# Rescheduling the decode-sample steps and the quad stores and reloads across the up/down product slots

A Trainium2 kernel in raw Bass, reviewed for correctness before it was run.

## The reference

~~~python
import math
import jax, jax.numpy as jnp
from jax import lax
import numpy as np
D_MODEL = 1024
BATCH = 1
SEQ = 2048
DEPTH = 1
DEC_BATCH = 8
DEC_SEQ = 4
PAST_LEN = 16384
PAGE_SIZE = 128
HG_WIDTH = D_MODEL // 2
HG_DK = 128
HG_DV = 128
HG_HEADS = HG_WIDTH // HG_DK
HG_CHUNK = 64
CM_WIDTH = D_MODEL - HG_WIDTH
CM_GROUPS = 4
CM_GROUP_DIM = CM_WIDTH // CM_GROUPS
CM_CHUNK = 128
IN_WIDTH = 4 * HG_WIDTH + 2 * CM_WIDTH
N_MEM = 256
X_HEADS = 4
X_HEAD_DIM = D_MODEL // X_HEADS
D_FF = 4 * D_MODEL
EPS = 1e-6
kernel_name = "hybrid_hgrn2_gmlp_memxattn_step"
def rmsnorm(x, g):
    xf = x.astype(jnp.float32)
    y = xf * lax.rsqrt(jnp.mean(xf * xf, axis=-1, keepdims=True) + EPS)
    return (y * g.astype(jnp.float32)).astype(x.dtype)
def layernorm(x, g, b):
    xf = x.astype(jnp.float32)
    mu = jnp.mean(xf, axis=-1, keepdims=True)
    var = jnp.mean(jnp.square(xf - mu), axis=-1, keepdims=True)
    y = (xf - mu) * lax.rsqrt(var + EPS)
    return (y * g.astype(jnp.float32) + b.astype(jnp.float32)).astype(x.dtype)
def hgrn2_chunk(S, inp):
    q, k, logf, v = inp
    C = q.shape[1]
    b = jnp.cumsum(logf, axis=1)
    causal = jnp.tril(jnp.ones((C, C), dtype=bool))
    diff = b[:, :, None] - b[:, None, :]
    decay = jnp.exp(jnp.where(causal[None, :, :, None, None], diff, -jnp.inf))
    A = jnp.einsum('bthk,bshk,btshk->bhts', q, k, decay)
    o = (jnp.einsum('bhts,bshv->bthv', A, v)
         + jnp.einsum('bthk,bhkv->bthv', q * jnp.exp(b), S))
    b_last = b[:, -1]
    k_dec = k * jnp.exp(b_last[:, None] - b)
    S_new = jnp.exp(b_last)[..., None] * S + jnp.einsum('bshk,bshv->bhkv', k_dec, v)
    return S_new, o
def hgrn2_scan(S0, q, k, logf, v):
    B, L = q.shape[0], q.shape[1]
    C = min(HG_CHUNK, L)
    n = L // C
    def to_chunks(a):
        return jnp.moveaxis(a.reshape(B, n, C, HG_HEADS, a.shape[-1]), 1, 0)
    S_last, o = lax.scan(hgrn2_chunk, S0, (to_chunks(q), to_chunks(k), to_chunks(logf), to_chunks(v)))
    o = jnp.moveaxis(o, 0, 1).reshape(B, L, HG_HEADS, HG_DV)
    return S_last, o
def chunk_gmlp(u, vn, w_s, b_s):
    B, L, _ = u.shape
    T = min(CM_CHUNK, L)
    n = L // T
    uu = u.reshape(B, n, T, CM_GROUPS, CM_GROUP_DIM)
    vv = vn.reshape(B, n, T, CM_GROUPS, CM_GROUP_DIM)
    wm = jnp.where(jnp.tril(jnp.ones((T, T), dtype=bool))[None], w_s[:, :T, :T], 0.0).astype(vn.dtype)
    mixed = jnp.einsum('gts,bnsgc->bntgc', wm, vv) + b_s[:, :T].T.astype(vn.dtype)[None, None, :, :, None]
    return (uu * mixed).reshape(B, L, CM_WIDTH)
def decoder_layer(x, S0, mem_k, mem_v, lb, g_mix, w_in, hg_norm_g, ln_v_g, ln_v_b, w_s, b_s,
                  w_out, g_cross, w_cq, w_co, g_mlp, w_up, w_down):
    B, L, _ = x.shape
    hn = rmsnorm(x, g_mix)
    z = hn @ w_in
    zq, zf, zi, zg, zu, zv = jnp.split(
        z, [HG_WIDTH, 2 * HG_WIDTH, 3 * HG_WIDTH, 4 * HG_WIDTH, 4 * HG_WIDTH + CM_WIDTH], axis=-1)
    hs = (B, L, HG_HEADS, HG_DK)
    zf32 = zf.astype(jnp.float32).reshape(hs)
    q = jax.nn.silu(zq.astype(jnp.float32)).reshape(hs)
    f = lb + (1.0 - lb) * jax.nn.sigmoid(zf32)
    logf = jnp.log(f)
    k = (1.0 - lb) * jax.nn.sigmoid(-zf32)
    v = zi.astype(jnp.float32).reshape(B, L, HG_HEADS, HG_DV)
    S_new, o = hgrn2_scan(S0.astype(jnp.float32), q, k, logf, v)
    o = o * lax.rsqrt(jnp.mean(o * o, axis=-1, keepdims=True) + EPS) * hg_norm_g.astype(jnp.float32).reshape(HG_HEADS, HG_DV)
    o_hg = (o.reshape(B, L, HG_WIDTH) * jax.nn.sigmoid(zg.astype(jnp.float32))).astype(x.dtype)
    u = jax.nn.gelu(zu)
    vn = layernorm(jax.nn.gelu(zv), ln_v_g, ln_v_b)
    o_cm = chunk_gmlp(u, vn, w_s, b_s)
    x = x + jnp.concatenate([o_hg, o_cm], axis=-1) @ w_out
    hq = (rmsnorm(x, g_cross) @ w_cq).reshape(B, L, X_HEADS, X_HEAD_DIM)
    s = jnp.einsum('blhd,bmhd->bhlm', hq.astype(jnp.float32), mem_k.astype(jnp.float32)) * (X_HEAD_DIM ** -0.5)
    p = jax.nn.softmax(s, axis=-1).astype(x.dtype)
    ca = jnp.einsum('bhlm,bmhd->blhd', p, mem_v.astype(x.dtype)).reshape(B, L, D_MODEL)
    x = x + ca @ w_co
    hm = rmsnorm(x, g_mlp) @ w_up
    x = x + jnp.square(jax.nn.relu(hm)) @ w_down
    return x, S_new, vn
def setup_inputs(seed: int = 0) -> dict:
    key = jax.random.key(seed)
    ks = jax.random.split(key, 32)
    def nrm(k, shape, scale):
        return jax.random.normal(k, shape, jnp.float32) * scale
    def gain(k, shape):
        return 1.0 + 0.02 * jax.random.normal(k, shape, jnp.float32)
    return {
        "x_prompt": nrm(ks[0], (BATCH, SEQ, D_MODEL), 1.0),
        "x_sample": nrm(ks[1], (DEC_BATCH, DEC_SEQ, D_MODEL), 1.0),
        "mem_prompt": nrm(ks[2], (BATCH, N_MEM, D_MODEL), 1.0),
        "state_hgrn": nrm(ks[3], (DEPTH, DEC_BATCH, HG_HEADS, HG_DK, HG_DV), 0.3),
        "cache_mem_k": nrm(ks[4], (DEPTH, DEC_BATCH, N_MEM, X_HEADS, X_HEAD_DIM), 1.0),
        "cache_mem_v": nrm(ks[5], (DEPTH, DEC_BATCH, N_MEM, X_HEADS, X_HEAD_DIM), 1.0),
        "lb_param": nrm(ks[6], (DEPTH + 1, HG_WIDTH), 0.5),
        "g_mix": gain(ks[7], (DEPTH, D_MODEL)),
        "w_in": nrm(ks[8], (DEPTH, D_MODEL, IN_WIDTH), D_MODEL ** -0.5),
        "hg_norm_g": gain(ks[9], (DEPTH, HG_WIDTH)),
        "ln_v_g": gain(ks[10], (DEPTH, CM_WIDTH)),
        "ln_v_b": nrm(ks[11], (DEPTH, CM_WIDTH), 0.02),
        "w_s": nrm(ks[12], (DEPTH, CM_GROUPS, CM_CHUNK, CM_CHUNK), CM_CHUNK ** -0.5),
        "b_s": gain(ks[13], (DEPTH, CM_GROUPS, CM_CHUNK)),
        "w_out": nrm(ks[14], (DEPTH, D_MODEL, D_MODEL), D_MODEL ** -0.5),
        "g_cross": gain(ks[15], (DEPTH, D_MODEL)),
        "g_mem": gain(ks[16], (DEPTH, D_MODEL)),
        "w_cq": nrm(ks[17], (DEPTH, D_MODEL, D_MODEL), D_MODEL ** -0.5),
        "w_ck": nrm(ks[18], (DEPTH, D_MODEL, D_MODEL), D_MODEL ** -0.5),
        "w_cv": nrm(ks[19], (DEPTH, D_MODEL, D_MODEL), D_MODEL ** -0.5),
        "w_co": nrm(ks[20], (DEPTH, D_MODEL, D_MODEL), D_MODEL ** -0.5),
        "g_mlp": gain(ks[21], (DEPTH, D_MODEL)),
        "w_up": nrm(ks[22], (DEPTH, D_MODEL, D_FF), D_MODEL ** -0.5),
        "w_down": nrm(ks[23], (DEPTH, D_FF, D_MODEL), D_FF ** -0.5),
        "g_final": gain(ks[24], (D_MODEL,)),
    }
def reference(x_prompt, x_sample, mem_prompt, state_hgrn, cache_mem_k, cache_mem_v,
              lb_param, g_mix, w_in, hg_norm_g, ln_v_g, ln_v_b, w_s, b_s, w_out,
              g_cross, g_mem, w_cq, w_ck, w_cv, w_co, g_mlp, w_up, w_down, g_final):
    lb_all = jnp.cumsum(jax.nn.softmax(lb_param.astype(jnp.float32), axis=0), axis=0)
    xp, xs = x_prompt, x_sample
    S_p_list, S_s_list, mk_list, mv_list, cmv_list = [], [], [], [], []
    for l in range(DEPTH):
        lb = lb_all[l].reshape(HG_HEADS, HG_DK)
        mem_n = rmsnorm(mem_prompt, g_mem[l])
        mk = (mem_n @ w_ck[l]).reshape(BATCH if False else mem_prompt.shape[0], N_MEM, X_HEADS, X_HEAD_DIM)
        mv = (mem_n @ w_cv[l]).reshape(mem_prompt.shape[0], N_MEM, X_HEADS, X_HEAD_DIM)
        S0_p = jnp.zeros((xp.shape[0], HG_HEADS, HG_DK, HG_DV), jnp.float32)
        xp, S_p, _ = decoder_layer(xp, S0_p, mk, mv, lb, g_mix[l], w_in[l], hg_norm_g[l], ln_v_g[l], ln_v_b[l],
                                   w_s[l], b_s[l], w_out[l], g_cross[l], w_cq[l], w_co[l], g_mlp[l], w_up[l], w_down[l])
        xs, S_s, vn_s = decoder_layer(xs, state_hgrn[l], cache_mem_k[l], cache_mem_v[l], lb, g_mix[l], w_in[l],
                                      hg_norm_g[l], ln_v_g[l], ln_v_b[l], w_s[l], b_s[l], w_out[l], g_cross[l],
                                      w_cq[l], w_co[l], g_mlp[l], w_up[l], w_down[l])
        S_p_list.append(S_p.astype(state_hgrn.dtype))
        S_s_list.append(S_s.astype(state_hgrn.dtype))
        mk_list.append(mk.astype(cache_mem_k.dtype))
        mv_list.append(mv.astype(cache_mem_v.dtype))
        cmv_list.append(vn_s)
    y_prompt = rmsnorm(xp, g_final)
    y_sample = rmsnorm(xs, g_final)
    state_hgrn_prompt = jnp.stack(S_p_list)
    state_hgrn_sample = jnp.stack(S_s_list)
    mem_k_prompt = jnp.stack(mk_list)
    mem_v_prompt = jnp.stack(mv_list)
    cm_v_sample = jnp.stack(cmv_list)
    return (y_prompt, y_sample, state_hgrn_prompt, state_hgrn_sample, mem_k_prompt, mem_v_prompt, cm_v_sample)
_drawn_inputs = setup_inputs
def setup_inputs(seed=0):
    import zlib
    import numpy as np
    out = dict(_drawn_inputs(seed))
    spreads = {}
    factors = {'hg_norm_g': 8.0,
     'ln_v_g': 7.622,
     'ln_v_b': 7.611,
     'b_s': 6.128,
     'g_cross': 8.0,
     'g_mem': 2.848,
     'g_mlp': 3.258,
     'g_final': 8.174}
    for name, (base, spread) in spreads.items():
        noise = np.random.default_rng([zlib.crc32(name.encode()), seed]).standard_normal(out[name].shape)
        drawn = base * np.exp(spread * noise) if base else spread * noise
        out[name] = __import__('jax').numpy.asarray(drawn.astype(out[name].dtype))
    for name, factor in factors.items():
        out[name] = (out[name] * factor).astype(out[name].dtype)
    return out
~~~

## The kernel before

This version passed the check below.

Parts that the change does not touch are left out, as marked.

~~~python
import concourse.bass as bass
from concourse import mybir
from contextlib import ExitStack
F32 = mybir.dt.float32
F32R = mybir.dt.float32r
ACT = mybir.ActivationFunctionType
ALU = mybir.AluOpType
AX = mybir.AxisListType
P = 128
D = 1024
KD = D // P
SEQ = 2048
BT = 512
NB = SEQ // BT
TT = BT // P
HG = 512
H = 4
FF = 4096
NM = 256
MT = NM // P
XD = 256
DB, DS = 8, 4
NS = DB * DS
EPS = 1e-6
RING = 8
RAW = 4
LEVELS = 8
GROUP = 32
GROUP_LEVELS = 6
UNITS = TT * 2
ATT_SCALE = XD ** -0.5
BLOCKS = ("first", "second", "third", "last")
BIG = ("up0", "up1", "down0", "down1")
GU = 4
NQ = 7
KQ = 4
SLOTS = GU * NQ
TOTAL = len(BIG) * SLOTS
W_TILES = {"mem": 4 * KD, **{b: 12 * KD for b in BLOCKS}, **{b: SLOTS * KQ for b in BIG}}
SETS = 2 * GU * KQ
QUAD = ((0, 0), (1, 1), (0, 1), (1, 0))
CHAIN = (0, 1, 2, 2, 1, 0, 3)
FRESH = (0, 1, 5)
RAW_OF = (0, None, 0, None, 2, 1, 3)
W_FROM = (("w", 0, 0), ("t", 0), ("t", 1), ("w", 1, 1), ("t", 2), ("w", 1, 0), ("t", 3))
FOLD0, FOLD1 = 8 * KD, 12 * KD
GROUPS = 12
ROWS_AT = {4: 1, 6: 0}
STORES = (6, 6, 2, 2)
WARM = 20
SWAP = 4
FILL = (5, 3, 2, 3, 2, 4, 3, 2)
FILLERS = (29, 56)
FILLER_HI = {"zq": range(29, 33), "kt": range(33, 36), 0: range(36, 40), 1: range(40, 44), 2: range(44, 46), 3: range(46, 48),
             4: range(48, 50), 5: range(50, 52), 6: range(52, 56)}
FILLER_TURN = {30: 0, 33: 1, 36: 2}
SG = NS + DS
SLV = 3
KV = 3
S_WEIGHTS = ([("zqf", "w_in", 0, 0), ("zig", "w_in", 0, D), ("zuv", "w_in", 0, 2 * D), ("wo", "w_out", 0, 0),
              ("cq", "w_cq", 0, 0), ("co", "w_co", 0, 0)]
             + [(f"up{j}", "w_up", 0, j * D) for j in range(4)] + [(f"dn{j}", "w_down", j * D, 0) for j in range(4)])
S_ORDER = [name for name, *_ in S_WEIGHTS]
V_GROUPS = ((0, 1, 2), (3, 4, 5), (6, 7))
PE_STEPS = (["n1", "zqf", "zt", "zig", "lv", "kt", "zuv", "o", "mix", "st0", "st1", "ot", "wo", "n2", "cq", "qt"]
            + [s for p in range(DB // 2) for s in (f"kt{2 * p}", f"kt{2 * p + 1}", f"sc{p}")]
            + ["pt", "pv0", "pv1", "pv2", "cat", "co", "n3"] + [s for j in range(4) for s in (f"up{j}", f"ht{j}")]
            + [f"dn{j}" for j in range(4)])
ACT_STEPS = (["rstd_n1", "sig", "logf", "decays", "gate", "kd_rows", "zv_gelu", "zu_gelu", "rstd_ln", "o_rows", "rstd_o",
              "rstd_n2"]
             + [s for p in range(DB // 2) for s in (f"kts{2 * p}_0", f"kts{2 * p + 1}_0", f"s_rows{p}")]
             + ["p_exp", "pt_0", "ca0", "rstd_n3", "rstd_y"])
DVE_STEPS = (["var_n1", "xn1", "xt1", "zfq", "qq", "args", "scaled", "zig_rows", "att", "zuv_rows", "var_ln", "vn", "qe",
              "var_o", "mixed_cm", "mixed", "vm", "new0", "new1", "xt_ot", "x_wo", "var_n2", "xn2", "xt2", "q_rows",
              "qt_cols"]
             + [f"kts{r}_1" for r in range(DB)] + ["max", "p_rows", "pt_1", "ca1", "ca2", "xt_ca", "x_co", "var_n3", "xn3",
                                                   "xt3"]
             + [s for j in range(4) for s in (f"sq{j}", f"hts{j}")] + [f"x_dn{j}" for j in range(4)] + ["var_y", "y"])
PHASES = ("mem",) + BLOCKS + BIG
SAMPLE_STEPS = ([("first", e) for e in range(1, 7)] + [("second", e) for e in range(1, 8)]
                + [("third", e) for e in range(1, 8)] + [("last", e) for e in range(1, 7)])
SAMPLE_AT = dict(zip((n for n in range(4, TOTAL) if n % NQ in (0, 4) and n % SLOTS), SAMPLE_STEPS))
SAMPLE_LOADS = {0: ("first", 0), **SAMPLE_AT}
SAMPLE_BEFORE = {n - 1: key for n, key in SAMPLE_AT.items() if key in (("first", 2), ("first", 5), ("second", 7))}
def before(per, phase):
    return sum(per[p] for p in PHASES[:PHASES.index(phase)])
class Event:
    def __init__(self, sem, step=1, prime=0, block=0, big=0, up=None, down=None, **per):
        self.sem, self.step, self.prime = sem, step, prime
        groups = {**{p: block for p in BLOCKS}, **{p: big for p in BIG}}
        if up is not None:
            groups.update({p: up for p in BIG[:2]})
        if down is not None:
            groups.update({p: down for p in BIG[2:]})
        self.names = {"mem": 0, **groups, **per}
        assert tuple(self.names) == PHASES
        self.per = {k: v if isinstance(v, int) else len(v) for k, v in self.names.items()}
    def at(self, pos, i):
        if isinstance(i, (str, tuple)):
            i = self.names[pos].index(i)
        return (i + (before(self.per, pos) + 1)) * self.step + self.prime
class Links:
    def __init__(self, sem):
        self.sem, self.n = sem, 0
    def next(self):
        self.n += 1
        return self.n
def block_jobs(pos):
    norm3 = [(0, ("n3", c)) for c in range(2)] if pos != "first" else []
    jobs = [(1, "zf")] + norm3 + [(0, "zi"), (1, "zq"), (1, "kt"), (0, "zv"), (0, "zg")]
    for u in range(UNITS):
        h = 1 if u < SWAP else 0
        jobs += {6: [(1, "zu")], 7: [(1, "otu")]}.get(u, []) + [(h, ("out", u))]
        jobs += [(1, "mix")] if u == 6 else []
    jobs += [(1, ("wo", 0)), (0, "oto"), (1, ("n2", 0)), (0, ("wo", 1))]
# ... lines 116 to 120 left out
def product_of(n):
    g, i = divmod(n % SLOTS, NQ)
    return BIG[n // SLOTS], ("x", g, i)
def big_jobs(pos):
    jobs = [((n + 1) % 2, ("x", n // NQ, n % NQ)) for n in range(SLOTS)]
    return jobs[:1] + [(0, ("n3", c)) for c in range(2)] + jobs[1:] if pos == "up0" else jobs
def fold_order():
# ... lines 128 to 141 left out
def weight_tiles(job):
    name = job if isinstance(job, str) else job[0]
    if name in ("zf", "zq", "zi", "zg", "zv", "zu", "wo", "sc", "co", "ck", "cv"):
        return KD
    return KQ if name == "x" else 0
class Steps:
    def __init__(self, sem, names):
# ... lines 149 to 153 left out
class Jobs:
    def __init__(self):
        self.lists = {"mem": mem_jobs(), **{b: block_jobs(b) for b in BLOCKS}, **{b: big_jobs(b) for b in BIG}}
        self.of, self.counts = {}, {}
        for phase, jobs in self.lists.items():
            tiles = done = 0
            uses = [0, 0]
            for h, job in jobs:
# ... lines 162 to 164 left out
                tiles += n
                done += not n and job != "mix"
            assert tiles == W_TILES[phase], (phase, tiles)
            self.counts[phase] = (uses[0], uses[1], tiles, done)
    def per(self, i):
        return {phase: self.counts[phase][i] for phase in PHASES}
def program(nc, I, O):
    jobs = Jobs()
    ctx = ExitStack()
    def sb(name, shape, dt=F32, stack=ctx):
        return stack.enter_context(nc.sbuf_tensor(name, shape, dt))
    def sem(name):
        return ctx.enter_context(nc.semaphore(name))
    def event(name, **per):
        return Event(sem(name), **per)
    w_pairs = nc.dram_tensor("w_pairs", [W_TILES["first"] * P, 2 * 512], F32).ap()
    w_sums = nc.dram_tensor("w_sums", [SETS * P, 4 * 512], F32).ap()
    x_rows_h = nc.dram_tensor("x_rows_h", [SEQ, D], F32).ap()
    xt_h = nc.dram_tensor("xt_h", [2 * 4 * P, 4 * 512], F32).ap()
    ht_h = nc.dram_tensor("ht_h", [2 * GU * 4 * P, 4 * 512], F32).ap()
    with ctx:
# ... lines 186 to 217 left out
        with ExitStack() as z:
            raws = [sb(f"raws{i}", [P, KQ, BT], F32, z) for i in range(4)]
        a_hi = sb("a_hi", [P, KD, BT], F32R)
        a_lo = sb("a_lo", [P, KD, BT], F32R)
# ... lines 222 to 258 left out
        with ExitStack() as z:
            pair1 = [sb(n, [P, KQ, BT], F32R, z) for n in ("pair1_hi", "pair1_lo")]
            quad_a, quad_b = (sb(f"quad{i}", [P, 4, 512], F32, z) for i in (0, 1))
            with ExitStack() as y:
                pair0_lo = sb("pair0_lo", [P, KQ, BT], F32R, y)
                sb("below_pair0_hi", [P, 4 * D], F32, y)
                pair0_hi = sb("pair0_hi", [P, KQ, BT], F32R, y)
            relu = sb("relu", [P, 4, BT], F32, z)
            xn = sb("xn", [P, TT, D], F32, z)
            nx = [sb(f"nx{i}", [P, D], F32, z) for i in range(2)]
        with ExitStack() as z:
            sb("below_sum1", [P, 2 * D], F32, z)
            sum1 = sb("sum1", [P, KQ, BT], F32, z)
            sb("below_sum0", [P, 4 * D], F32, z)
            sum0 = sb("sum0", [P, KQ, BT], F32, z)
# ... lines 274 to 358 left out
        half = [ctx.enter_context(nc.psum_tensor(f"half{i}", [P, 4, 512], F32)) for i in range(2)]
# ... lines 360 to 454 left out
        SQ = slice(0, NS)
# ... lines 456 to 550 left out
        def _(sp):
# ... lines 552 to 586 left out
            def load_folded(pos, i0):
                if pos == "first" and i0 == FOLD0:
                    for i in range(FOLD0 - RAW, FOLD0):
                        sp.wait_ge(w_split.sem, w_split.at(pos, i))
                        store_pair(i)
                    for m, n in zip(m_stored, STORES):
                        sp.wait_ge(m.sem, m.at("mem", n - 1))
                if pos != "first":
# ... lines 595 to 657 left out
            def block_loads(pos, row, last):
# ... lines 659 to 682 left out
                load_gain(I["g_mlp"][0:1, :])
                if not last:
                    load_nx(0, row + BT)
                    load_nx(1, row + BT)
                load_folded(pos, 10 * KD)
                for t in (2, 3) if not last else ():
                    sp.wait_ge(xn_ready.sem, xn_ready.at(pos, ("n1", t - 2)))
                    load_nx(t, row + BT)
                load_folded(pos, 11 * KD)
            def load_set(c):
                g, k = divmod(c % (SETS // 2), KQ)
                w = I["w_up"][0][:, g * 1024:g * 1024 + 1024] if c < SETS // 2 else I["w_down"][0][g * 1024:g * 1024 + 1024, :]
                sp.dma_start(w_in_raw[c % 2][:].rearrange("p (h a) c -> p h (a c)", h=2),
                             w.rearrange("(h k p) c -> p h k c", h=2, k=KQ)[:, :, k, :]).then_inc(w_set_in[c % 2].sem, 16)
            sets_begun = [0]
            def next_set():
                c = sets_begun[0]
                sets_begun[0] += 1
                if 0 < c <= SETS:
                    sp.wait_ge(comb_ready.sem, comb_ready.at("second", c - 1))
                    sp.dma_start(w_sums[(c - 1) * P:c * P, :], w_comb[:].rearrange("p a c -> p (a c)")
                                 ).then_inc(comb_out.sem, 16)
                if c < SETS:
                    load_set(c)
            def big_tile(a, g, i, k):
                kind, *at = W_FROM[i]
                if kind == "t":
                    c = (a // 2) * (SETS // 2) + g * KQ + k
                    return w_sums[c * P:c * P + P, at[0] * 512:at[0] * 512 + 512]
                r, c = at[0] * 512 + k * P, at[1] * 512
                if a < 2:
                    return I["w_up"][0][r:r + P, g * 1024 + c:g * 1024 + c + 512]
                return I["w_down"][0][g * 1024 + r:g * 1024 + r + P, c:c + 512]
            def load_big(a):
                pos = BIG[a]
                for n in range(SLOTS):
                    for k in range(KQ):
                        if a or n:
                            load_tile(a, n, k)
                        for back in (3, 4):
                            key = SAMPLE_LOADS.get(a * SLOTS + n - back)
                            if key:
                                sample_piece(*key, (back - 3) * KQ + k)
            def load_tile(a, n, k):
                t = n * KQ + k
                s = t % RAW
                sp.wait_ge(w_split.sem, w_split.at(BIG[a], t) - RAW)
                sp.dma_start(w_raw[:, s, :], big_tile(a, *divmod(n, NQ), k)).then_inc(w_in[s].sem, 16)
            def load_product(name, k):
                _, w, row, col = S_WEIGHTS[S_ORDER.index(name)]
                sp.dma_start(w_s[k // 4][:, k % 4, :], I[w][0][row + P * k:row + P * k + P, col:col + D]
                             ).then_inc(w_s_in[k // 4], 16)
            def load_kv(kind, r, t):
                b, _ = kv_loads(kind, r)
                sp.dma_start(kv[b][:, t, :], I["cache_mem_" + kind][0, r, t * P:t * P + P].rearrange("p h d -> p (h d)")
                             ).then_inc(kv_in[b], 16)
            def load_gain_s(name):
                sp.dma_start(gain_s[:], I[name][0:1, :].broadcast_to([NS, D])).then_inc(gain_s_in, 16)
            def sample_consts(n):
                with nc.allow_non_contiguous_dma(reason="small constants"):
                    if n < H:
                        sp.dma_start(own[head_rows(n), :], I["c_own"]).then_inc(s_consts_in, 16)
                        sp.dma_start(masks_s[head_rows(n)], I["c_masks_s"]).then_inc(s_consts_in, 16)
                    elif n == H:
                        sp.dma_start(tri_own[:], I["c_tri_own"]).then_inc(s_consts_in, 16)
                    elif n <= H + 2 * DB:
                        r, part = divmod(n - H - 1, 2)
# ... lines 750 to 753 left out
                        if part == 1:
                            sp.dma_start(b4[rows, :], I["b_s"][0, :, 0:DS].rearrange("g t -> t g")
                                         ).then_inc(s_consts_in, 16)
            def sample_piece(pos, e, i):
                if pos == "first":
                    if e == 0:
# ... lines 760 to 797 left out
                if pos == "third":
# ... lines 799 to 806 left out
                    if 4 <= e:
                        if i == 0:
                            sp.wait_ge(*step("co" if e == 4 else f"up{e - 5}"))
                        load_product(f"up{e - 4}", i)
                if pos == "last" and 1 <= e <= 4:
                    if i == 0:
# ... lines 813 to 817 left out
            for b in range(1, NB):
                block_loads(BLOCKS[b], b * BT, b == NB - 1)
            for k in range(KQ):
                load_tile(0, 0, k)
            sp.wait_ge(*done("last", ("sc", 1)))
# ... lines 823 to 827 left out
            sp.dma_start(O[2][0, 0].rearrange("h k v -> k h v"), state[:]).then_inc(s_out, 16)
            for a in range(len(BIG)):
                load_big(a)
                if a == 0:
# ... lines 832 to 846 left out
        def _(pool):
# ... lines 848 to 860 left out
            for s in range(RING):
                pool.sem_inc(w_stored[s].sem, 16)
            first, after = FILLERS
            sums_from = 1 + FOLD0 - (after - first)
            with pool.Fori(0, first // RING) as g:
                for k in range(RING):
# ... lines 867 to 869 left out
            for i in range(first // RING * RING, first):
                split(0, i % RING, i // RING * RING, i // RING * RING, 0)
            for i in range(first, after):
                if i in FILLER_TURN:
                    pool.wait_ge(scaled_ready.sem, scaled_ready.at("first", FILLER_TURN[i]))
                pool.wait_ge(filler_hi, i - first + 1)
                nc.gpsimd.tensor_tensor(w_lo[:, i % RING, :], w_raw[:, i % RAW, :], w_hi[:, i % RING, :].bitcast(F32),
                                        ALU.subtract).then_inc(w_split.sem, 1)
            with pool.Fori(0, (FOLD0 - after) // RING) as g:
                for k in range(RING):
                    split(g, k, after, after, after - first)
            for c in range(SETS):
                w, t = w_in_raw[c % 2], w_comb
# ... lines 883 to 890 left out
                nc.gpsimd.tensor_tensor(t[:, 3, :], w[:, 2, :], t[:, 1, :], ALU.subtract).then_inc(comb_ready.sem, 1)
            with pool.Fori(0, len(BIG) * SLOTS * KQ // RING) as g:
                for k in range(RING):
                    if k % 2 == 0:
# ... lines 895 to 898 left out
        def _(pe):
            pe.sem_inc(w_used.sem, RING)
            for h in range(2):
                pe.sem_inc(evacuated[h].sem, 1)
            def begin(pos, job, needs=(), back=1):
                h, use, *_ = jobs.of[pos, job]
                last = {h: use - back}
                for j in needs:
                    hj, uj, *_ = jobs.of[pos, j]
                    last[hj] = max(last.get(hj, uj), uj)
                for hj, uj in sorted(last.items()):
                    pe.wait_ge(evacuated[hj].sem, evacuated[hj].at(pos, uj))
                return half[h]
            def gemm(pos, job, kind, hi, lo, tiles=4, needs=(), ks=range(KD), turns=None, after=None):
                tiles_in, t0 = weight_tiles(job), jobs.of[pos, job][2]
                ks = list(ks)[:tiles_in]
                turns = range(tiles_in) if turns is None else turns
                ps = begin(pos, job, needs) if turns[0] == 0 and after is None else out_of(pos, job)
                for i in turns:
# ... lines 918 to 927 left out
                    for j in range(tiles):
                        if i == 0 and after is not None:
                            if j == 0:
                                pe.wait_ge(lo_half_ready.sem, lo_half_ready.at(pos, after))
                            if j == 2:
                                pe.wait_ge(*out(pos, after))
                        c = slice(j * P, j * P + P)
                        if kind == "T":
# ... lines 936 to 943 left out
                    m.then_inc(w_used.sem, 1)
            def transposes(pos, job, tiles, needs=(), back=1, bank0=0):
                ps = begin(pos, job, needs, back)
                for i, t in enumerate(tiles):
# ... lines 948 to 1378 left out
        def _(act):
# ... lines 1380 to 1563 left out
            def block_scalar(pos, b, last):
# ... lines 1565 to 1668 left out
                for g in range(2):
                    for t in range(TT):
                        exps(g, t)
                    if g == 0:
                        if not last:
                            n1_squares(pos, 0)
                        round_hi(pos, ("pt", g), b_hi[:, 0:4, :], out_of(pos, ("pt", g))[:])
# ... lines 1676 to 1709 left out
            def operand_high(n):
                i, unit = n % NQ, n // NQ
                act.wait_ge(*product_done(n - 2))
                if i in (1, 2, 3, 4):
# ... lines 1714 to 1719 left out
            def weights_high(n, half):
                pos, t = BIG[n // SLOTS], n % SLOTS * KQ + 2 * half
                for i in (t, t + 1):
                    act.wait_ge(w_in[i % RAW].sem, w_in[i % RAW].at(pos, i // RAW))
# ... lines 1724 to 1726 left out
            def raws_again(n):
                i, unit = n % NQ, n // NQ
                if i < 3 or unit == 4 * GU - 1:
                    return
# ... lines 1731 to 1738 left out
            def quad_free(e):
                q, unit = CHAIN[e % NQ], e // NQ
                if unit:
                    act.wait_ge(*in_big(h_out[q], unit - 1, GU))
# ... lines 1743 to 1746 left out
            def up_out(e):
                i, q = e % NQ, CHAIN[e % NQ]
                pos, job = product_of(e)
                if i in (3, 4, 5):
# ... lines 1751 to 1755 left out
            def up_squared(e):
                q = CHAIN[e % NQ]
                act.wait_ge(*product_out(e))
                nc.scalar.activation(quads[q][:], quads[q][:], ACT.Square).then_inc(act_sem, 1)
                act.wait_ge(act_sem, link.next())
                h_stored(e)
            def h_stored(e):
                i, unit = e % NQ, e // NQ
                q = CHAIN[i]
                if i < 6:
                    act.wait_ge(*in_big(h_ready, 3 * unit + i - 3, 3 * GU))
                act.dma_start(ht_to(unit, q), quads[q][:].rearrange("p k c -> p (k c)")).then_inc(h_out[q].sem, 16)
            def x_loaded(ph, q):
                pos = BIG[ph]
                if ph == 2:
                    act.wait_ge(*in_big(h_out[q], 2 * GU - 1, GU))
                    act.wait_ge(x_out.sem, x_out.at("last", 0))
                else:
                    act.wait_ge(y_out[q].sem, y_out[q].at("down0", 0))
                act.dma_start(quads[q][:], x_rows_of(ph - 2, q, x_rows_h)).then_inc(xq_in[q].sem, 16)
            sunk = [0, 0]
            def square_of(q, t, tile, c):
# ... lines 1778 to 1783 left out
                sunk[i] = link.next()
            def y_squared(ph, q):
                pos, p, a = BIG[ph], ph - 2, QUAD[q][0]
                act.wait_ge(x_ready[q].sem, x_ready[q].at(pos, 0))
                c0 = {2: 0, 0: 4, 1: 8, 3: 12}[q]
# ... lines 1789 to 1791 left out
                act.sem_inc(y_squares.sem, 1)
            def y_stored(ph, tag, order):
                pos = BIG[ph]
                act.wait_ge(y_rstd.sem, y_rstd.at(pos, 0 if tag == "ya" else 1))
                for q in order:
                    act.wait_ge(y_gained.sem, y_gained.at(pos, {2: 0, 1: 1, 0: 2, 3: 3}[q]))
                    for t in range(TT):
                        c = stat(tag) + t
                        ins = nc.scalar.activation(quads[q][:, t, :], quads[q][:, t, :], ACT.Copy, scale=rstd[:, c:c + 1])
                    ins.then_inc(act_sem, 1)
                    act.wait_ge(act_sem, link.next())
                    act.dma_start(x_rows_of(ph - 2, q, O[0][0]), quads[q][:]).then_inc(y_out[q].sem, 16)
            def last_rows():
                pos = "down1"
                y_stored(3, "ya", (2,))
                for t in range(TT):
                    act.wait_ge(x_rows, t + 1)
                    square_of(3, t, 12 + t, 12 + t)
                act.wait_ge(act_sem, link.n)
                act.sem_inc(ssq_ready.sem, 1)
                rsqrt(pos, "yb", TT)
                act.wait_ge(y_rstd.sem, y_rstd.at(pos, 1))
                act.wait_ge(y_gained.sem, y_gained.at(pos, 1))
                for t in range(TT):
                    nc.scalar.activation(quads[1][:, t, :], quads[1][:, t, :], ACT.Copy, scale=rstd[:, 8 + t:9 + t]
                                         ).then_inc(y_left, 1)
            def slot(n):
                ph, l = divmod(n, SLOTS)
                pos, e, m = BIG[ph] if n < TOTAL else None, n - 1, n + 1
                up = 0 <= e < 2 * SLOTS
                first = n in SAMPLE_AT
                if up and first:
                    up_out(e)
                if m < TOTAL and n != 1:
                    weights_high(m, 0)
                raws_again(n)
                if n == 0:
                    n3_copy("up0", 0)
                    weights_high(1, 1)
                    operand_high(1)
                    n3_copy("up0", 1)
                    for c in range(2):
                        n3_stored("up0", c)
                    weights_high(2, 0)
                    operand_high(2)
                    n3_scaled("last")
                    act.wait_ge(x_scaled.sem, x_scaled.at("last", 1))
                    x_stored(NB - 1)
                    return
                if m < TOTAL and m % NQ not in (1, 3):
                    if n != 1:
                        operand_high(m)
                    weights_high(m, 1)
                if up and not first:
                    up_out(e)
                if m < TOTAL and m % NQ in (1, 3):
                    weights_high(m, 1)
                    operand_high(m)
                if up and e % NQ == 6:
                    up_squared(e)
                if n in SAMPLE_BEFORE:
                    sample_scalar_before(*SAMPLE_BEFORE[n])
                if n in SAMPLE_AT:
                    sample_scalar(n, *SAMPLE_AT[n])
                if up and e % NQ in (3, 4, 5):
                    h_stored(e)
                if ph >= 2 or n == TOTAL:
                    q = {25: 2, 26: 1, 27: 0}.get(l)
                    if q is not None:
                        y_squared(ph, q)
                    if l == 27:
                        rsqrt(pos, "ya", TT)
                if n == 3 * SLOTS:
                    y_stored(2, "ya", (0, 2))
                    y_squared(2, 3)
                    rsqrt("down0", "yb", TT)
                    x_loaded(3, 0)
                if n == 3 * SLOTS + 1:
                    y_stored(2, "yb", (1, 3))
                    x_loaded(3, 2)
                    x_loaded(3, 1)
                if n == 3 * SLOTS + 2:
                    x_loaded(3, 3)
                if ph == 1 and l in (26, 27):
                    x_loaded(2, {26: 2, 27: 1}[l])
                if n == 2 * SLOTS:
                    x_loaded(2, 0)
                if n == 2 * SLOTS + 1:
                    x_loaded(2, 3)
            for b in range(NB):
                block_scalar(BLOCKS[b], b, b == NB - 1)
            for n in range(TOTAL):
                slot(n)
            last_rows()
        @block.vector
        def _(dve):
            link = Links(dve_sem)
            def mean_square(pos, tag, n, inv):
                c = slice(stat(tag), stat(tag) + n)
                nc.vector.tensor_scalar(var[:, c], ss[:, c], inv, EPS, ALU.mult, ALU.add).then_inc(var_ready.sem, 1)
            def newton(pos, tag, n, inv):
                mean_square(pos, tag, n, inv)
                refine(pos, tag, n)
            def refine(pos, tag, n):
                c = slice(stat(tag), stat(tag) + n)
                dve.wait_ge(rstd0_ready.sem, rstd0_ready.at(pos, tag))
                nc.vector.scalar_tensor_tensor(yt[:, c], y0[:, c], -0.5, y0[:, c], ALU.mult, ALU.mult
                                               ).then_inc(dve_sem, 1)
                dve.wait_ge(dve_sem, link.next())
                nc.vector.tensor_tensor(yt[:, c], yt[:, c], var[:, c], ALU.mult).then_inc(dve_sem, 1)
                dve.wait_ge(dve_sem, link.next())
                nc.vector.scalar_tensor_tensor(rstd[:, c], yt[:, c], 1.5, y0[:, c], ALU.add, ALU.mult
                                               ).then_inc(dve_sem, 1)
# ... lines 1905 to 2088 left out
            def product_added(job, name, ps):
# ... lines 2090 to 2098 left out
                dve.wait_ge(*step(name))
            def sample_vector_before(pos, e):
                if (pos, e) == ("first", 2):
                    dve.wait_ge(*step("logf"))
# ... lines 2103 to 2145 left out
            def sample_vector(n, pos, e):
# ... lines 2147 to 2250 left out
                if (pos, e) in ups:
                    j = ups[pos, e]
                    product_rows(f"up{j}", ps, [t[:] for t in relu_s]).then_inc(dve_sem, 1)
                    dve.wait_ge(dve_sem, link.next())
                    for t in relu_s:
# ... lines 2256 to 2263 left out
            def block_vector(pos, last):
# ... lines 2265 to 2434 left out
                for g in range(2):
                    dve.wait_ge(*done(pos, ("sc", g)))
                    for t in range(TT + 1):
                        if t < TT:
                            row_max(g, t)
                        if t:
                            normalised(g, t - 1)
                    if g == 0 and not last:
                        dve.wait_ge(g_mix_in, 16)
                        n1_rows_scaled(pos, 0)
# ... lines 2445 to 2449 left out
                if last:
                    operand_low(0)
                    add_to_x(pos, ("co", 0), 0)
                    gained(pos, "n3", 0)
# ... lines 2454 to 2485 left out
            def operand_sum(n):
                i, unit = n % NQ, n // NQ
                lo = sum_of[n % 2][:]
                if i == 1:
# ... lines 2490 to 2494 left out
                if i == 3:
# ... lines 2496 to 2499 left out
                    dve.wait_ge(*sums_done(unit, 3))
            def operand_low(n):
                i, unit = n % NQ, n // NQ
                dve.wait_ge(*in_big(operand_hi, n))
                hi, lo = operand[n % 2]
                src = sum_of[n % 2][:] if RAW_OF[i] is None else raws[RAW_OF[i]][:]
                nc.vector.tensor_tensor(lo[:], src, hi[:].bitcast(F32), ALU.subtract).then_inc(operand_ready.sem, 1)
            def raw_sums(n):
                unit = n // NQ
                dve.wait_ge(*in_big(operand_ready, n))
                summed(raws[2][:], raws[0], raws[2], ALU.subtract)
                dve.wait_ge(*sums_done(unit, 1))
                summed(raws[0][:], raws[3], raws[2], ALU.subtract)
            def up_added(e):
                i, unit, q = e % NQ, e // NQ, CHAIN[e % NQ]
                pos, job = product_of(e)
                dve.wait_ge(*done(pos, job))
# ... lines 2517 to 2519 left out
            def up_squared(e):
                q = CHAIN[e % NQ]
                dve.wait_ge(*product_out(e))
                nc.vector.scalar_tensor_tensor(quads[q][:], quads[q][:], 0.0, quads[q][:], ALU.max, ALU.mult
                                               ).then_inc(h_ready.sem, 1)
            def down_added(e):
                i, q = e % NQ, CHAIN[e % NQ]
                pos, job = product_of(e)
                l = e % SLOTS
# ... lines 2529 to 2536 left out
                if l >= SLOTS - 4:
                    dve.wait_ge(*out(pos, job))
                    dve.sem_inc(x_ready[q].sem, 1)
            def y_gain(ph, q):
                pos, b = BIG[ph], QUAD[q][1]
                dve.wait_ge(gain_in.sem, gain_in.at("down0", "y"))
                dve.wait_ge(y_squares.sem, y_squares.at(pos, {2: 0, 1: 1, 0: 2, 3: 3}[q]))
# ... lines 2544 to 2557 left out
            def last_rows():
                pos, product = "down1", ("x", GU - 1, NQ - 1)
                ps = out_of(pos, product)
                dve.wait_ge(*product_out(TOTAL - 8))
                for t in range(TT):
                    dve.wait_ge(rows_done, t + 1)
                    nc.vector.tensor_tensor(quads[3][:, t, :], ps[:, t, :], quads[3][:, t, :], ALU.add
                                            ).then_inc(x_rows, 1)
                y_variance(pos, "yb", 8, 12, TT, (ssq_ready.sem, ssq_ready.at(pos, "yb")))
                y_norm(pos, "yb", TT, 12)
                y_finished(3, "yb")
            def y_finished(q, tag):
                pos, c, b = "down1", stat(tag), QUAD[q][1]
                dve.wait_ge(y_rstd.sem, y_rstd.at(pos, 0 if tag == "ya" else 1))
                if q == 0:
                    dve.wait_ge(y_squares.sem, y_squares.at(pos, 2))
                for t in range(TT):
                    ins = nc.vector.scalar_tensor_tensor(quads[q][:, t, :], quads[q][:, t, :], rstd[:, c + t:c + t + 1],
                                                         gain[:, b * 512:b * 512 + 512], ALU.mult, ALU.mult)
                    if q == 3 or t == TT - 1:
                        ins.then_inc(y_rows, 1)
            def slot(n):
                ph, l = divmod(n, SLOTS)
                pos, e, m = BIG[ph], n - 1, n + 1
                if n == 0:
                    add_to_x("last", ("co", 1), 1)
                    gained("last", "n3", 1)
                    operand_sum(1)
                    operand_low(1)
                    raw_sums(1)
                    n3_statistics("last")
                    return
                if m < TOTAL and n not in SAMPLE_AT:
                    operand_sum(m)
                if e < 2 * SLOTS:
                    if e % NQ in (3, 4, 5):
                        up_added(e)
                else:
                    down_added(e)
                if n in SAMPLE_AT:
                    operand_sum(m)
                if m < TOTAL:
                    operand_low(m)
                if n in SAMPLE_BEFORE:
                    sample_vector_before(*SAMPLE_BEFORE[n])
                if n in SAMPLE_AT:
                    sample_vector(n, *SAMPLE_AT[n])
                if m < TOTAL and m % NQ == 1:
                    raw_sums(m)
                if e < 2 * SLOTS and e % NQ in (3, 4, 5):
                    up_squared(e)
                if ph >= 2 and l >= SLOTS - 2:
                    y_gain(ph, {26: 2, 27: 1}[l])
                if ph >= 2 and l == SLOTS - 1:
                    y_variance(pos, "ya", 0, 4, TT, (y_squares.sem, y_squares.at(pos, 2)))
                    y_norm(pos, "ya", TT, (ph - 2) * 2 * TT)
                if n == 3 * SLOTS - 1:
                    y_gain(2, 0)
                if n == TOTAL - 1:
                    y_finished(0, "ya")
                if n == 3 * SLOTS:
                    y_variance("down0", "yb", 8, 12, TT, (y_squares.sem, y_squares.at("down0", 3)))
                    y_norm("down0", "yb", TT, TT)
                    y_gain(2, 3)
            for b in BLOCKS:
                block_vector(b, b == "last")
            for n in range(TOTAL):
                slot(n)
            last_rows()
_INS = ["x_prompt", "x_sample", "mem_prompt", "state_hgrn", "cache_mem_k", "cache_mem_v", "lb_param", "g_mix", "w_in",
        "hg_norm_g", "ln_v_g", "ln_v_b", "w_s", "b_s", "w_out", "g_cross", "g_mem", "w_cq", "w_ck", "w_cv", "w_co",
        "g_mlp", "w_up", "w_down", "g_final"]
_OUTS = [(1, 2048, 1024), (8, 4, 1024), (1, 1, 4, 128, 128), (1, 8, 4, 128, 128), (1, 1, 256, 4, 256),
         (1, 1, 256, 4, 256), (1, 8, 4, 512)]
def kernel(**inputs):
# ... lines 2633 to 2650 left out
    for name in _INS + list(consts):
        a = _np.ascontiguousarray(inputs[name] if name in inputs else consts[name].astype(_np.float32))
        arrays[f"in_{name}"] = a
        I[name] = nc.dram_tensor(f"in_{name}", a.shape, _mybir.dt.from_np(a.dtype), kind="ExternalInput").ap()
    O = [nc.dram_tensor(f"out_{i}", shape, F32, kind="ExternalOutput").ap() for i, shape in enumerate(_OUTS)]
# ... lines 2656 to 2659 left out
~~~

## The change

The change evens out the work per slot in the seven-product up and down phases. Sample steps move to slots with n % 7 equal to 1 or 4, away from the slots that carry `raw_sums` and `up_squared`. `piece_tiles` spreads the matching loads more evenly between the weight-tile loads. Stores of the squared activations of products 3, 4 and 5 of a unit are issued one slot later, the quads for "down0" are reloaded in the order the down products use them, and in slots 1 to 3 of each down phase the vector engine prepares the next operand before it waits for a reloaded quad.

~~~diff
--- before.py
+++ after.py
@@ -78,10 +78,18 @@
              + [s for j in range(4) for s in (f"sq{j}", f"hts{j}")] + [f"x_dn{j}" for j in range(4)] + ["var_y", "y"])
 PHASES = ("mem",) + BLOCKS + BIG
 SAMPLE_STEPS = ([("first", e) for e in range(1, 7)] + [("second", e) for e in range(1, 8)]
                 + [("third", e) for e in range(1, 8)] + [("last", e) for e in range(1, 7)])
-SAMPLE_AT = dict(zip((n for n in range(4, TOTAL) if n % NQ in (0, 4) and n % SLOTS), SAMPLE_STEPS))
-SAMPLE_LOADS = {0: ("first", 0), **SAMPLE_AT}
+SAMPLE_AT = dict(zip((n for n in range(4, TOTAL) if n % NQ in (1, 4) and n not in (2 * SLOTS + 1, 3 * SLOTS + 1)),
+                     SAMPLE_STEPS))
+def piece_tiles():
+    at = [0] + list(SAMPLE_AT)
+    keys = [("first", 0)] + list(SAMPLE_STEPS)
+    pieces = {}
+    for n, after, key in zip(at, at[1:], keys):
+        for i in range(8):
+            pieces[(n + 3) * KQ + (i if after - n == 3 else i * 3 // 2)] = (*key, i)
+    return pieces
 SAMPLE_BEFORE = {n - 1: key for n, key in SAMPLE_AT.items() if key in (("first", 2), ("first", 5), ("second", 7))}
 def before(per, phase):
     return sum(per[p] for p in PHASES[:PHASES.index(phase)])
 class Event:
@@ -712,18 +720,16 @@
                 r, c = at[0] * 512 + k * P, at[1] * 512
                 if a < 2:
                     return I["w_up"][0][r:r + P, g * 1024 + c:g * 1024 + c + 512]
                 return I["w_down"][0][g * 1024 + r:g * 1024 + r + P, c:c + 512]
+            pieces = piece_tiles()
             def load_big(a):
-                pos = BIG[a]
                 for n in range(SLOTS):
                     for k in range(KQ):
                         if a or n:
                             load_tile(a, n, k)
-                        for back in (3, 4):
-                            key = SAMPLE_LOADS.get(a * SLOTS + n - back)
-                            if key:
-                                sample_piece(*key, (back - 3) * KQ + k)
+                        if (a * SLOTS + n) * KQ + k in pieces:
+                            sample_piece(*pieces[(a * SLOTS + n) * KQ + k])
             def load_tile(a, n, k):
                 t = n * KQ + k
                 s = t % RAW
                 sp.wait_ge(w_split.sem, w_split.at(BIG[a], t) - RAW)
@@ -1819,8 +1825,10 @@
                 ph, l = divmod(n, SLOTS)
                 pos, e, m = BIG[ph] if n < TOTAL else None, n - 1, n + 1
                 up = 0 <= e < 2 * SLOTS
                 first = n in SAMPLE_AT
+                if n == 3 * SLOTS + 1:
+                    x_loaded(3, 0)
                 if up and first:
                     up_out(e)
                 if m < TOTAL and n != 1:
                     weights_high(m, 0)
@@ -1846,39 +1854,36 @@
                     up_out(e)
                 if m < TOTAL and m % NQ in (1, 3):
                     weights_high(m, 1)
                     operand_high(m)
+                if 0 <= e - 1 < 2 * SLOTS and (e - 1) % NQ in (3, 4, 5):
+                    h_stored(e - 1)
                 if up and e % NQ == 6:
                     up_squared(e)
                 if n in SAMPLE_BEFORE:
                     sample_scalar_before(*SAMPLE_BEFORE[n])
                 if n in SAMPLE_AT:
                     sample_scalar(n, *SAMPLE_AT[n])
-                if up and e % NQ in (3, 4, 5):
-                    h_stored(e)
                 if ph >= 2 or n == TOTAL:
                     q = {25: 2, 26: 1, 27: 0}.get(l)
                     if q is not None:
                         y_squared(ph, q)
                     if l == 27:
                         rsqrt(pos, "ya", TT)
                 if n == 3 * SLOTS:
-                    y_stored(2, "ya", (0, 2))
                     y_squared(2, 3)
                     rsqrt("down0", "yb", TT)
-                    x_loaded(3, 0)
+                    y_stored(2, "ya", (0, 2))
                 if n == 3 * SLOTS + 1:
-                    y_stored(2, "yb", (1, 3))
+                    y_stored(2, "yb", (1,))
                     x_loaded(3, 2)
+                    y_stored(2, "yb", (3,))
                     x_loaded(3, 1)
                 if n == 3 * SLOTS + 2:
                     x_loaded(3, 3)
-                if ph == 1 and l in (26, 27):
-                    x_loaded(2, {26: 2, 27: 1}[l])
-                if n == 2 * SLOTS:
-                    x_loaded(2, 0)
-                if n == 2 * SLOTS + 1:
-                    x_loaded(2, 3)
+                if ph == 2 and l < 3:
+                    for q in {0: (0, 1), 1: (2,), 2: (3,)}[l]:
+                        x_loaded(2, q)
             for b in range(NB):
                 block_scalar(BLOCKS[b], b, b == NB - 1)
             for n in range(TOTAL):
                 slot(n)
@@ -2586,25 +2591,28 @@
                     operand_low(1)
                     raw_sums(1)
                     n3_statistics("last")
                     return
+                reloaded = ph >= 2 and l in (1, 2, 3)
                 if m < TOTAL and n not in SAMPLE_AT:
                     operand_sum(m)
+                if reloaded:
+                    operand_low(m)
                 if e < 2 * SLOTS:
                     if e % NQ in (3, 4, 5):
                         up_added(e)
                 else:
                     down_added(e)
                 if n in SAMPLE_AT:
                     operand_sum(m)
-                if m < TOTAL:
+                if m < TOTAL and not reloaded:
                     operand_low(m)
-                if n in SAMPLE_BEFORE:
-                    sample_vector_before(*SAMPLE_BEFORE[n])
                 if n in SAMPLE_AT:
                     sample_vector(n, *SAMPLE_AT[n])
                 if m < TOTAL and m % NQ == 1:
                     raw_sums(m)
+                if n in SAMPLE_BEFORE:
+                    sample_vector_before(*SAMPLE_BEFORE[n])
                 if e < 2 * SLOTS and e % NQ in (3, 4, 5):
                     up_squared(e)
                 if ph >= 2 and l >= SLOTS - 2:
                     y_gain(ph, {26: 2, 27: 1}[l])
~~~

## The check

The check is the build for the chip, then a run in the instruction-level simulator with its race detector on. The run must end, and the outputs must be finite and agree with the reference within bounds. The ways it can end:

A. it passes
B. a data race: two accesses to the same memory (SBUF, PSUM or DRAM) that nothing orders, a PSUM bank conflict among them
C. a semaphore race: a wait that different increments can meet, or an increment or clear that is not ordered with a wait and can change what the wait sees
D. deadlock or hang: instructions wait on each other for ever, whether the build finds the cycle, the simulator stops, or the run times out
E. NaN or inf turns up in an output or on the way
F. wrong values: finite, but they differ from the reference by more than the check allows
G. a read of memory that was never written or still holds another tile's data, or an access out of bounds
H. the build refuses the kernel: no space, an operand or instruction that the hardware rules do not allow, or a check of the builder such as low-precision accumulation
I. the chip stops the program with an error

## The review, before the run

**Slot arithmetic.** With SLOTS = 28, the new `SAMPLE_AT` starts 4, 8, 11, 15, 18, 22, 25, 29 and its 26th entry is 99. All 26 steps are placed. Slots 57 and 85 are skipped, so no sample slot has `reloaded` true; otherwise `operand_low(m)` would precede `operand_sum(m)`.

**`piece_tiles`.** A gap of 3 uses offsets 0..7. Longer gaps use 0,1,3,4,6,7,9,10. The next key starts at offset 12 or 16 or later, so dictionary keys never collide. The largest is (95+3)*4+10 = 402, below 448. Only ("last", 6) gets no pieces, and the visible branch for that block needs `1 <= e <= 4`.

**SP deadlock.** The latest piece for a step at slot s sits at slot s+1, tile 3 at most. Its `load_tile` needs the split of slot s, whose high part ACT makes in slot s-1. The `SAMPLE_BEFORE` slots hold too, because `weights_high(m, 1)` precedes `sample_scalar_before`. SP blocks on slot n's step only once it reaches slot n+3.

**Late `h_stored`.** Product 5 of a unit is stored at the next n % 7 == 0. `up_out` of the next product 0 comes one slot later and waits through `quad_free`. At the boundary, `h_stored(54)` and `up_squared(55)` both run in slot 56. `x_loaded(2, 0)`, `(2, 1)`, `(2, 2)` and `(2, 3)` come after the stores they wait for.

**down0 to down1.** `y_squared(2, 3)` and `rsqrt` now precede `y_stored(2, "ya", ...)`. Their inputs come from DVE slot 84, which waits on nothing that moved behind them. `x_loaded(3, q)` always follows its `y_stored`. `operand_low(86)` ahead of `down_added(84)` needs `product_done(84)` and nothing that waits for `down_added(84)`, so no cycle forms.

**Least trusted place: the PSUM half that a sample borrows.** `big_jobs` puts product n in half (n+1)%2, and the two halves fill all eight banks. Each product leaves through one quad, `CHAIN = (0, 1, 2, 2, 1, 0, 3)`.

The operands are Winograd's: `raw_sums` forms A11-A21, then A22-(A11-A21). Quad 3 receives only product 6, yet its block needs P1+P6+P7-P4. That sum can exist only if products 0, 2, 4 and 6 accumulate in one PSUM half. Products 1 and 3 likewise share the other. `FRESH = (0, 1, 5)` lists exactly the products that start a new sum.

A sample at slot n most plausibly borrows half n%2. ACT evacuates product n-1 first (`if up and first: up_out(e)`), and DVE likewise runs `up_added` or `down_added` early. That is harmless only if product n+1 is fresh. The old slots 0 and 4 gave products 1 and 5, both fresh. The new residue 1 gives product 2, which is not fresh.

At n = 8, product 7 (P1 of unit 1) sits in half 0, and product 8 runs in half 1. `up_out(7)` copies P1 to quad 0. The sample then overwrites half 0, and product 9 accumulates onto sample data instead of P1.

Quads 1, 2 and 3 of the unit would then be wrong. This would recur at 15, 22, 29 and other residue-1 slots. The PSUM section of the Trainium skill says such a clear or overwrite of another group's partial sum raises no error and shows only in the numbers.

The semaphores would still order these accesses, so no race is expected: the sample follows the evacuation, and the later product follows the sample. The values stay finite.

The PE code is not shown and the diff leaves it alone. The change would be safe only if PE ran the sample before product n, in the half of products 1, 3 and 5. ACT does operand and weight preparation before `sample_scalar`, which fits a sample beside or after product n.

Chances: A 0.22, B 0.07, C 0.02, D 0.06, E 0.01, F 0.57, G 0.02, H 0.02, I 0.01.

Forecast: F

## The result

The version gave wrong values.

~~~text
output 0 (1, 2048, 1024): relative error 7.898e-01 (under 2e-2 is asked for); farthest at (0, 1987, 508): -20.253658294677734 for 30.43392562866211
output 1 (8, 4, 1024): relative error 1.407e-06 (under 2e-2 is asked for); farthest at (2, 2, 853): -1.8008308410644531 for -1.8007744550704956
output 2 (1, 1, 4, 128, 128): relative error 2.669e-06 (under 2e-2 is asked for); farthest at (0, 0, 1, 34, 13): 0.5214627981185913 for 0.5214754939079285
output 3 (1, 8, 4, 128, 128): relative error 2.331e-06 (under 2e-2 is asked for); farthest at (0, 1, 3, 11, 104): -0.15661311149597168 for -0.15662837028503418
output 4 (1, 1, 256, 4, 256): relative error 4.978e-07 (under 2e-2 is asked for); farthest at (0, 0, 98, 1, 185): -7.073732852935791 for -7.073745250701904
output 5 (1, 1, 256, 4, 256): relative error 4.969e-07 (under 2e-2 is asked for); farthest at (0, 0, 114, 3, 133): -6.317490100860596 for -6.317502498626709
output 6 (1, 8, 4, 512): relative error 6.057e-07 (under 2e-2 is asked for); farthest at (0, 7, 2, 491): 23.64022445678711 for 23.640277862548828
~~~

## The repair

A later version passed the same check. Against the failing version:

~~~diff
--- before.py
+++ after.py
@@ -73,19 +73,19 @@
 DVE_STEPS = (["var_n1", "xn1", "xt1", "zfq", "qq", "args", "scaled", "zig_rows", "att", "zuv_rows", "var_ln", "vn", "qe",
               "var_o", "mixed_cm", "mixed", "vm", "new0", "new1", "xt_ot", "x_wo", "var_n2", "xn2", "xt2", "q_rows",
               "qt_cols"]
              + [f"kts{r}_1" for r in range(DB)] + ["max", "p_rows", "pt_1", "ca1", "ca2", "xt_ca", "x_co", "var_n3", "xn3",
                                                    "xt3"]
              + [s for j in range(4) for s in (f"sq{j}", f"hts{j}")] + [f"x_dn{j}" for j in range(4)] + ["var_y", "y"])
 PHASES = ("mem",) + BLOCKS + BIG
 SAMPLE_STEPS = ([("first", e) for e in range(1, 7)] + [("second", e) for e in range(1, 8)]
                 + [("third", e) for e in range(1, 8)] + [("last", e) for e in range(1, 7)])
-SAMPLE_AT = dict(zip((n for n in range(4, TOTAL) if n % NQ in (1, 4) and n not in (2 * SLOTS + 1, 3 * SLOTS + 1)),
+SAMPLE_AT = dict(zip((n for n in range(4, TOTAL) if n % NQ in (0, 4) and n % SLOTS),
                      SAMPLE_STEPS))
 def piece_tiles():
     at = [0] + list(SAMPLE_AT)
     keys = [("first", 0)] + list(SAMPLE_STEPS)
     pieces = {}
     for n, after, key in zip(at, at[1:], keys):
         for i in range(8):
             pieces[(n + 3) * KQ + (i if after - n == 3 else i * 3 // 2)] = (*key, i)
     return pieces
~~~

## Why

The fault is the new placement rule, `if n % NQ in (1, 4) and n not in (2 * SLOTS + 1, 3 * SLOTS + 1)`. It moves sample steps from slots with residue 0 mod 7 to slots with residue 1.

`big_jobs` gives product n the half `(n + 1) % 2`, and the two `half` tensors of `[P, 4, 512]` F32 fill all eight banks. A sample step that runs on the PE therefore has to borrow a half. The placements that passed fit the half `n % 2`, which held product n-1 and will hold product n+1.

Within a unit of seven, products 0, 2, 4 and 6 use one half and products 1, 3 and 5 the other. `FRESH = (0, 1, 5)` names the products that start a new sum; the rest add to what their half holds. The borrowed half is free only when product n+1 is fresh:

- Residue 0: the half last held product 6 of the previous unit, and product 1 comes next. It is fresh.
- Residue 4: the half last held product 3, and product 5 comes next. It is fresh.
- Residue 1: the half holds product 0, and product 2 comes next. It is not fresh.

Slot 8 shows it. Product 7, the first of unit 1, is in half 0. `up_out(7)` copies it to quad 0, the sample step writes half 0, and product 9 adds to what the sample left.

The even products form a running sum, read out into quads 2, 1 and 3 (`CHAIN`). Where the sample overwrote or cleared the half, quads 1, 2 and 3 of that unit then lack the first product, while quad 0 does not.

The residue-1 sample slots are 8, 15, 22, 29, 36, 43, 50, 64, 71, 78, 92 and 99. Slots 29, 36, 43 and 50 lie in all four units of "up1".

The message agrees. Only output 0, the prompt rows that pass through these products, is wrong, at 7.898e-01. Both states, the memory outputs and the sample outputs match to within 3e-6. So the sample computes correctly and does its damage outside itself.

The farthest element, row 1987 and column 508, lies in the second 1024 rows, in their second 512, and in the first 512 columns. By `QUAD` that is quad 3 of "down1", one of the affected quads. The message names no race, which fits accesses that are ordered but wrongly placed.

The repair changes one expression, back to `n % NQ in (0, 4) and n % SLOTS`. Every sample then comes before a fresh product, so the partial sum survives. This is a cure: the values agree.

Everything else in the change stays in the passing version and passes with the old sample slots: `piece_tiles`, the later `h_stored(e - 1)`, the reordered `x_loaded` and `y_stored`, the early `operand_low(m)` under `reloaded`, and the moved `sample_vector_before`.

The PE's sample code is not shown, nor the line that reads `FRESH`; what that tuple means is inferred from its name and from the sums the quads need. That a sample takes half `n % 2` is inferred from the two placements that passed and the one that failed. Which of the twelve steps write PSUM, and over which partitions and columns, is not settled either. Keeping residue 1 and putting the lost sum back through the PE would be another possible remedy (not run).

## On a chip

By this explanation a chip would also give wrong numbers in the prompt output and report no error, since the accesses are ordered and only the contents of the half are lost. This rests on the code and on the Trainium skill's page "PSUM — Partial Sum Buffer", which says that hardware does not guard one accumulation group against another. No chip run is shown.

## The review in hindsight

The forecast was right, and the cause it gave fits the repair. The step that decided it was the test "That is harmless only if product n+1 is fresh." It came from laying `FRESH = (0, 1, 5)` beside the half `(n+1)%2` and comparing the old residues 0 and 4 with the new residue 1.

The supporting step was reading the even products as one running sum. Quad 3 receives only product 6, so the earlier terms of its block must already be in PSUM. That showed a half can hold live data after it has been evacuated once.

The review also worked slot 8 with numbers, and it kept values apart from races by noting that the semaphores still order the accesses. It closed the stores, the reloads and the load pieces, and the repair leaves all of those in place.

It named the borrowed half as an inference ("most plausibly borrows half n%2") and stated what would make the change safe. No real flaw shows in that chain.

## What to carry to other kernels

When work is moved to another slot of a software pipeline and borrows an accumulator there, check what the next user of that accumulator does: start a new sum, or add to the old one. Having been copied out once does not make a PSUM region free if a later product still accumulates onto it. Semaphores and the race detector can be content with such a move when every access is ordered; here the run showed it only in the numbers.
